# Two-layer gated transformer block; layer 1 attends over low-rank latent keys

A Trainium2 kernel in Tile, and a series of changes to it. Each change is traced through the code, then its result is given.

Projections and layer 1's scores use a high and a low F32R half per operand, and `mm3` adds three TensorE matmuls per product in PSUM. Layer 1's attention walks 64 units (8 head pairs, 4 query groups, 2 heads) in one software-pipelined loop: trip `n` computes scores of unit `n`, shifts and exponentiates unit `n - 1`, folds unit `n - 2`, and runs `av` on an earlier pair of units. `manual_schedule` keeps the written order on PE, Activation, DVE and Pool, while tile dependencies and slot releases order the engines against each other. Numerators go to `c_d` and softmax sums to `s_d`; the `invert` generators turn the sums into reciprocals in `r_d`. `layer1_out` multiplies the two, projects with the eight `w_out1` blocks held in old key tiles, `v4` slots and a late `wx` pool, adds the residual and normalises.

## The inputs

The reference program's inputs, by name, type and shape:

~~~text
x: float32 [1, 1024, 1024]
c: float32 [1, 1024]
ctx: float32 [1, 256, 1024]
c_ctx: float32 [1024]
norm_g: float32 [2, 1024]
w_ada: float32 [2, 1024, 3072]
b_ada: float32 [2, 3072]
w_in0: float32 [1, 1024, 2816]
sink0: float32 [1, 8]
gm_ln_g: float32 [1, 512]
gm_ln_b: float32 [1, 512]
gm_ws: float32 [1, 8, 128, 128]
gm_bs: float32 [1, 8, 128]
w_out0: float32 [1, 1024, 1024]
w_in1: float32 [1, 1024, 1440]
q_norm: float32 [1, 256]
w_qb: float32 [1, 256, 1536]
kv_norm: float32 [1, 128]
w_kvb: float32 [1, 128, 2048]
w_out1: float32 [1, 1024, 1024]
final_g: float32 [1024]
~~~

## The kernel

This version passes the check below. Parts that the changes do not touch are left out, as marked.

~~~python
from contextlib import ExitStack
import concourse.bass as bass
import concourse.tile as tile
from concourse import mybir
from concourse.masks import make_identity
F32 = mybir.dt.float32
F32R = mybir.dt.float32r
BF16 = mybir.dt.bfloat16
AF = mybir.ActivationFunctionType
ALU = mybir.AluOpType
AX = mybir.AxisListType
PSUM = bass.MemoryType.PSUM
DRAM = bass.MemoryType.DRAM
P = 128
D = 1024
KC = D // P
TL = 1024
TC = 256
T = TL + TC
NT = T // P
NTL = TL // P
GROUPS = [(0, 512), (512, 512), (1024, 256)]
EPS = 1e-6
NEG = -1e30
PTS = 5
class Kernel:
    def __init__(self, tc, ins, out):
        self.tc = tc
        self.nc = tc.nc
        self.i = ins
        self.out = out
        self.n = 0
        self.loads = []
    def nm(self, s):
        self.n += 1
        return f"{s}_{self.n}"
    def pool(self, es, name, bufs=1, **kw):
        return es.enter_context(self.tc.tile_pool(name=name, bufs=bufs, **kw))
    def t(self, pool, shape, dt, tag, bufs=None):
        kw = {} if bufs is None else {"bufs": bufs}
        return pool.tile(shape, dt, tag=tag, name=self.nm(tag), **kw)
    def wide(self):
        return self.t(self.ps, [P, 1024], F32, "s", bufs=2)
    def bank(self):
        return self.t(self.ps, [P, 512], F32, "b", bufs=self.banks)
    def open_psum(self):
        self.es_ps = ExitStack()
        self.ps = self.pool(self.es_ps, "ps", space=PSUM)
        self.banks = 4
    def hi(self, eng, hi, src):
        nc = self.nc
        if eng == "A":
            nc.scalar.copy(hi, src)
        elif eng == "V":
            nc.vector.tensor_copy(hi, src)
        else:
            nc.gpsimd.tensor_copy(hi, src)
    def lo(self, eng, lo, src, hi):
        e = self.nc.vector if eng == "V" else self.nc.gpsimd
        e.tensor_tensor(lo, src, hi.bitcast(F32), op=ALU.subtract)
    def mm3(self, out, ah, al, bh, bl, start, stop):
        mm = self.nc.tensor.matmul
        mm(out, lhsT=ah, rhs=bh, start=start, stop=False)
        mm(out, lhsT=ah, rhs=bl, start=False, stop=False)
        mm(out, lhsT=al, rhs=bh, start=False, stop=stop)
    def rstd(self, v, n):
        nc = self.nc
        r = self.t(self.small, [P, n], F32, "rs_r", bufs=4)
        w = self.t(self.small, [P, n], F32, "rs_w", bufs=4)
        nc.gpsimd.tensor_tensor(r, v, self.mhalf[:, 0:n], op=ALU.pow)
        nc.vector.tensor_tensor(w, r, r, op=ALU.mult)
        nc.vector.tensor_tensor(w, w, v, op=ALU.mult)
        nc.vector.tensor_scalar(w, w, -0.5, 1.5, op0=ALU.mult, op1=ALU.add)
        nc.vector.tensor_tensor(r, r, w, op=ALU.mult)
        return r
    def rms(self, ss, n, width):
        v = self.t(self.small, [P, n], F32, "rs_v", bufs=4)
        self.nc.vector.tensor_scalar(v, ss, 1.0 / width, EPS, op0=ALU.mult, op1=ALU.add)
        return self.rstd(v, n)
    def load(self, out, src):
        ins = self.nc.sync.dma_start(out, src)
        for prev in self.loads[-2:]:
            self.tc.add_manual_dep(ins.ins, prev.name,
                                   mybir.DependencyInfo(mybir.DependencyClass.NoSync, mybir.DependencyReason.DATA),
                                   reason="load order")
        self.loads.append(ins.ins)
        return ins
    def raw(self, src, shape, load=None):
        r = self.t(self.rawp, [P, D], F32, "raw", bufs=2)
        n = 1
        for s in shape[1:]:
            n *= s
        v = r[:, 0:n]
        if len(shape) == 3:
            v = v.rearrange("p (a b) -> p a b", a=shape[1])
        (load or self.nc.sync.dma_start)(v, src)
        return v
    def wblock(self, pool, src, kc=KC, eng=("A", "G"), load=None):
        raw = self.raw(src, [P, kc, P], load)
        step = min(4, kc)
        out = []
        for k in range(0, kc, step):
            h = self.t(pool, [P, step, P], F32R, "w_hi", bufs=4)
            l = self.t(pool, [P, step, P], F32R, "w_lo", bufs=4)
            self.hi(eng[0], h, raw[:, k:k + step])
            self.lo(eng[1], l, raw[:, k:k + step], h)
            out += [(h[:, j], l[:, j]) for j in range(step)]
        return out
    def project(self, w, xh, xl, g0, gn):
        ps = self.bank()[:, 0:gn]
        for _ in self.project_steps(ps, w, xh, xl, g0, gn, len(w)):
            pass
        return ps
    def project_steps(self, ps, w, xh, xl, g0, gn, step):
        for k, (wh, wl) in enumerate(w):
            self.mm3(ps, wh, wl, xh[:, k, g0:g0 + gn], xl[:, k, g0:g0 + gn], k == 0, k == len(w) - 1)
            if k % step == step - 1 and k < len(w) - 1:
                yield
    def silu2(self, out, ps):
        nc = self.nc
        nc.scalar.activation(out, ps, AF.Tanh, scale=0.5)
        nc.vector.scalar_tensor_tensor(out, out, 1.0, ps, op0=ALU.add, op1=ALU.mult)
    def run(self):
        nc = self.nc
        with ExitStack() as es:
# ... lines 126 to 130 left out
            self.ident = cp.tile([P, P], F32, name="ident")
            make_identity(nc, self.ident)
            self.ones = cp.tile([P, 64], F32, name="ones")
            nc.vector.memset(self.ones, 1.0)
            self.identb = cp.tile([P, P], BF16, name="identb")
            nc.vector.tensor_copy(self.identb, self.ident)
            self.mhalf = cp.tile([P, 16], F32, name="mhalf")
            nc.vector.memset(self.mhalf, -0.5)
            self.m_prev = cp.tile([P, P], BF16, name="m_prev")
            self.m_next = cp.tile([P, P], BF16, name="m_next")
# ... lines 141 to 144 left out
            self.q_d = dr.tile([512, T], F32, name="q_d")
            self.u_d = dr.tile([512, T], F32, name="u_d")
            self.y_d = dr.tile([D, T], F32, name="y_d")
            self.c_d = dr.tile([D, TL], F32, name="c_d")
            self.x1_d = dr.tile([TL, D], F32, name="x1_d")
            self.g1_d = dr.tile([D, TL], F32, name="g1_d")
            self.pe_d = dr.tile([512, TL], F32, name="pe_d")
            self.s_d = dr.tile([8, 2, TL], F32, name="s_d")
            self.r_d = dr.tile([8, 2, TL], F32, name="r_d")
            self.gate_d = dr.tile([4, 2, 512], F32, name="gate_d")
            self.aT = [cp.tile([P, 2, KC], F32, name=f"aT{l}") for l in range(2)]
            self.sT = [cp.tile([P, 2, KC], F32, name=f"sT{l}") for l in range(2)]
# ... lines 157 to 162 left out
    def ada_setup(self, load):
        nc, i, cp = self.nc, self.i, self.cp
        cc = cp.tile([P, KC, 2], F32, name="cc")
        load(cc, i["ccT"])
        self.ng = cp.tile([P, 2, KC], F32, name="ng")
        load(self.ng, i["ngT"])
        self.bt = self.wap.tile([P, 3, 512], F32, name="bt", bufs=1)
        nc.gpsimd.memset(self.bt, 0.0)
        self.cs = cp.tile([P, KC, 32], F32, name="cs")
        nc.vector.memset(self.cs, 0.0)
        th = cp.tile([P, KC, 2], F32, name="cth")
        nc.scalar.activation(th, cc, AF.Tanh, scale=0.5)
        nc.vector.tensor_scalar(th, th, 0.5, 0.5, op0=ALU.mult, op1=ALU.add)
        nc.vector.tensor_tensor(self.cs[:, :, 0:2], th, cc, op=ALU.mult)
    def ada_step(self, bank, k, ps, load=None):
        nc, i = self.nc, self.i
        for h in range(2):
            wa = self.t(self.wap, [P, D], F32, "wa")
            layer, c0 = (bank, h * D) if bank < 2 else (h, 2 * D)
            (load or nc.sync.dma_start)(wa, i["w_ada"][layer, k * P:(k + 1) * P, c0:c0 + D])
            for g in (2 * h, 2 * h + 1):
                nc.tensor.matmul(ps[32 * g:32 * g + 32, 0:512], lhsT=self.cs[:, k, :],
                                 rhs=wa[:, (g % 2) * 512:(g % 2 + 1) * 512], start=k == 0, stop=k == KC - 1)
    def ada_end(self, bank, ps):
# ... lines 187 to 198 left out
        for r in range(2):
# ... lines 200 to 203 left out
            nc.vector.tensor_copy(v(self.sT[bank][:, r]), w(0))
    def gate_tile(self, pool, layer, r):
        g = self.t(pool, [P, 2, 512], F32, "gate_bc", bufs=1)
        for h in range(2):
            self.nc.sync.dma_start(g[:, h], self.gate_d[2 * layer + h, r].partition_broadcast(P))
        return g
    def layer0_in(self):
# ... lines 211 to 213 left out
        hh = hp.tile([P, KC, T], F32R, name="h0h")
        hl = hp.tile([P, KC, T], F32R, name="h0l")
# ... lines 216 to 220 left out
        self.vt = kp.tile([P, NT, P], F32, name="vt")
        self.kk = [[kp.tile([P, T], F32R, name=f"k{a}{b}") for a in "hl"] for b in range(2)]
# ... lines 223 to 226 left out
        def load(g0, gn):
            xs = []
            for j in range(gn // P):
                x = self.t(xp, [P, D], F32, "x", bufs=5)
                load_(x, i["xs"][g0 + j * P:g0 + (j + 1) * P, :])
                xs.append(x)
            return xs
        def norm(xs):
            n = len(xs)
            ss = self.t(self.small, [P, 4], F32, "ss")
            for j, x in enumerate(xs):
                junk = self.t(xp, [P, D], BF16, "junk", bufs=1)
                nc.scalar.activation(junk, x, AF.Square, accum_out=ss[:, j:j + 1])
            r = self.rms(ss[:, 0:n], n, D)
            for j in range(n):
                nc.vector.tensor_scalar_mul(xs[j], xs[j], r[:, j:j + 1])
        def flip(xs, c, tp):
            for j, x in enumerate(xs):
                nc.tensor.transpose(tp[:, j * P:(j + 1) * P], x[:, c * P:(c + 1) * P], self.ident)
            return tp
        def modulate(g0, gn, c, tp):
            rr = 0 if g0 < TL else 1
            hf = self.t(xp, [P, 512], F32, "hf", bufs=3)
            nc.scalar.activation(hf[:, :gn], tp[:, :gn], AF.Identity,
                                 bias=self.sT[0][:, rr, c:c + 1], scale=self.aT[0][:, rr, c:c + 1])
            self.hi("V", hh[:, c, g0:g0 + gn], hf[:, :gn])
            self.lo("V" if c % 2 else "G", hl[:, c, g0:g0 + gn], hf[:, :gn], hh[:, c, g0:g0 + gn])
# ... lines 254 to 281 left out
        ca = rp.tile([P, TL], F32, name="ca", bufs=1)
        sa = rp.tile([P, TL], F32, name="sa", bufs=1)
# ... lines 284 to 287 left out
        def qk(w, dst, g0, gn):
            ps = self.project(w, hh, hl, g0, gn)
            d = dst[:, g0:g0 + gn]
            nc.scalar.copy(d, ps)
            if g0 < TL:
                sh = self.t(xp, [P, 512], F32, "hf", bufs=3)
                nc.vector.stream_shuffle(sh, d, swap)
                nc.gpsimd.tensor_tensor(d, d, ca[:, g0:g0 + gn], op=ALU.mult)
                nc.vector.tensor_tensor(sh, sh, sa[:, g0:g0 + gn], op=ALU.mult)
                nc.vector.tensor_tensor(d, d, sh, op=ALU.add)
        ada = [(b, k) for b in (1, 2) for k in range(KC)]
        def ada_steps(n):
            for _ in range(n):
                if not ada:
                    return
                b, k = ada.pop(0)
                if k == 0:
                    self.ada_ps = self.bank()
                self.ada_step(b, k, self.ada_ps)
                if k == KC - 1:
                    self.ada_end(b, self.ada_ps)
# ... lines 309 to 338 left out
        sg = bp.tile([P, 4, T], F32, name="sg")
        es_m = ExitStack()
        mp = self.pool(es_m, "mp", bufs=2, side="right")
        vwh = mp.tile([P, KC, 640], F32R, name="vwh", bufs=1)
        vwl = mp.tile([P, KC, 640], F32R, name="vwl", bufs=1)
        wsT = mp.tile([P, 8, P], F32, name="wsT", bufs=1)
        lng = mp.tile([P, 512], F32, name="lng", bufs=1)
        lnb = mp.tile([P, 512], F32, name="lnb", bufs=1)
        bsb = mp.tile([P, 4, P], F32, name="bsb", bufs=1)
# ... lines 348 to 361 left out
        def spatial(t, z):
            tp = self.bank()
            for g in range(8):
                o = tp[64 * (g % 2):64 * (g % 2) + 64, (g // 2) * P:(g // 2 + 1) * P]
                nc.tensor.matmul(o, lhsT=z[:, g * 64:(g + 1) * 64], rhs=wsT[:, g], start=True, stop=True)
            tv = tp.rearrange("p (a b) -> p a b", a=4)
            nc.vector.tensor_tensor(tv, tv, bsb, op=ALU.add)
            u = sg[:, :, t * P:(t + 1) * P]
            nc.vector.tensor_tensor(u, u, tv, op=ALU.mult)
            nc.sync.dma_start(self.u_d[:, t * P:(t + 1) * P].rearrange("(a p) c -> p a c", p=P), u)
# ... lines 372 to 405 left out
        self.ya = {}
        def gate(j, kind):
            if kind == "a":
                w = wa0 if j == 0 else self.wblock(wp, i["w0"][13 + j])
# ... lines 410 to 442 left out
    def load_wo(self):
        self.es_wo = ExitStack()
        wop = self.pool(self.es_wo, "wo")
        self.woh = wop.tile([P, KC, D], F32R, name="woh")
        self.wol = wop.tile([P, KC, D], F32R, name="wol")
        for k in range(KC):
            raw = self.raw(self.i["w_out0"][k * P:(k + 1) * P, :], [P, D])
            self.hi("A", self.woh[:, k], raw)
            self.lo("G", self.wol[:, k], raw, self.woh[:, k])
    def attention0(self, ap):
        nc, i = self.nc, self.i
        scale = 64 ** -0.5
        nsink = ap.tile([P, 8], F32, name="nsink", bufs=1)
        nc.sync.dma_start(nsink, i["sink"].partition_broadcast(P))
        sink = ap.tile([P, 8], F32, name="sink", bufs=1)
        nc.vector.tensor_copy(sink, nsink)
        nc.vector.tensor_scalar_mul(nsink, nsink, -1.0)
        def queries(hp):
            qf = self.t(ap, [P, T], F32, "qf", bufs=1)
            nc.sync.dma_start(qf, self.q_d[hp * P:(hp + 1) * P, :])
            out = []
            for e in range(2):
                r, o = slice(64 * e, 64 * e + 64), slice(64 - 64 * e, 128 - 64 * e)
                qs = self.t(ap, [P, T], F32R, "qs", bufs=3)
                self.hi("A", qs[r], qf[r])
                self.lo("V", qs[o], qf[r], qs[r])
                out.append(qs)
            return out
# ... lines 471 to 503 left out
        def back(p, tiles):
# ... lines 505 to 513 left out
            return pt
        def av(hp, qt, pts, tiles, acc):
            o = (qt % 2) * P
            for j, kt in enumerate(tiles):
                for e in range(2):
                    nc.tensor.matmul(acc[64 * e:64 * e + 64, o:o + P],
                                     lhsT=self.vt[:, kt, (hp // 2) * 64:(hp // 2) * 64 + 64],
                                     rhs=pts[e][:, j], start=j == 0, stop=j == len(tiles) - 1)
            if qt % 2:
                cols = slice((qt - 1) * P, (qt + 1) * P)
                y = self.ya[hp][:, cols]
                nc.vector.scalar_tensor_tensor(y, acc[:, 0:2 * P], 0.5, y, op0=ALU.mult, op1=ALU.mult)
                nc.sync.dma_start(self.y_d[hp * P:(hp + 1) * P, cols], y)
        pend, pts, accs = [], {}, {}
        def finish(u):
            hp, qt, e, p, tiles = u
            pts[e] = back(p, tiles)
            if e == 1:
                if qt % 2 == 0:
                    accs[0] = self.bank()
                av(hp, qt, pts, tiles, accs[0])
# ... lines 535 to 548 left out
    def layer0_out(self):
# ... lines 550 to 553 left out
        def front(t):
# ... lines 555 to 580 left out
            return x, ss
        def back(t, x, ss):
            r = self.rms(ss[:, 0:1], 1, D)
            rr = 0 if t < NTL else 1
# ... lines 585 to 597 left out
        for t in range(NT):
            cur = (t, *front(t))
            if t == 0:
# ... lines 601 to 603 left out
                self.h1h = hp.tile([P, KC, T], F32R, name="h1h")
                self.h1l = hp.tile([P, KC, T], F32R, name="h1l")
# ... lines 606 to 611 left out
    def layer1_in(self):
# ... lines 613 to 615 left out
        self.qnh = lp.tile([P, 2, TL], F32R, name="qnh")
        self.qnl = lp.tile([P, 2, TL], F32R, name="qnl")
        self.kvh = lp.tile([P, T], F32R, name="kvh")
        self.kvl = lp.tile([P, T], F32R, name="kvl")
        self.pk = lp.tile([P, T], F32, name="pk")
        qn = lp.tile([P, 2], F32, name="qn")
        kn = lp.tile([P, 1], F32, name="kn")
# ... lines 623 to 625 left out
        cct = rp.tile([P, TL], F32, name="cct", bufs=1)
        sct = rp.tile([P, TL], F32, name="sct", bufs=1)
        def gates(js):
            for j in js:
                w = self.wblock(gp, i["w1g"][j])
                for g0, gn in GROUPS[:2]:
                    ps = self.project(w, self.h1h, self.h1l, g0, gn)
                    gg = self.t(gp, [P, 512], F32, "gg")
                    self.silu2(gg, ps)
                    nc.sync.dma_start(self.g1_d[j * P:(j + 1) * P, g0:g0 + gn], gg)
# ... lines 636 to 638 left out
        wh = ip.tile([P, KC, 416], F32R, name="w1h", bufs=1)
        wl = ip.tile([P, KC, 416], F32R, name="w1l", bufs=1)
# ... lines 641 to 649 left out
        def transposes(g0, gn, toks):
            n = gn // P
            srcs = ([(0, P), (P, 2 * P)] if g0 < TL else []) + [(256, 384), (320, 416)]
            for a, b in srcs:
# ... lines 654 to 668 left out
                else:
                    r = slice(64, 96)
                    pk = self.pk[r, cols]
                    nc.scalar.copy(pk, tp[r, :gn])
                    if g0 < TL:
                        nc.vector.stream_shuffle(f[r, :gn], pk, swap)
                        nc.vector.tensor_tensor(pk, pk, cct[r, cols], op=ALU.mult)
                        nc.vector.tensor_tensor(f[r, :gn], f[r, :gn], sct[r, cols], op=ALU.mult)
                        nc.vector.tensor_tensor(pk, pk, f[r, :gn], op=ALU.add)
        prev = None
        for g0, gn in GROUPS:
            toks = []
            c0 = 0 if g0 < TL else 160
            for j in range(gn // P):
                t0 = g0 + j * P
                ps = self.bank()
                for k in range(KC):
                    self.mm3(ps[:, c0:416], self.h1h[:, k, t0:t0 + P], self.h1l[:, k, t0:t0 + P],
                             wh[:, k, c0:416], wl[:, k, c0:416], k == 0, k == KC - 1)
                tok = self.t(ip, [P, 416], F32, "tok", bufs=6)
                nc.scalar.copy(tok[:, c0:416], ps[:, c0:416])
                ss = self.t(self.small, [P, 2], F32, "ss2")
                v = self.t(self.small, [P, 2], F32, "v2")
                junk = self.t(ip, [P, 256], F32, "junk", bufs=1)
                if g0 < TL:
                    nc.scalar.activation(junk, tok[:, 0:256], AF.Square, accum_out=ss[:, 0:1])
                    nc.vector.tensor_scalar(v[:, 0:1], ss[:, 0:1], 1.0 / 256, EPS, op0=ALU.mult, op1=ALU.add)
                else:
                    nc.vector.memset(v[:, 0:1], 1.0)
                nc.scalar.activation(junk[:, 0:P], tok[:, 256:384], AF.Square, accum_out=ss[:, 1:2])
                nc.vector.tensor_scalar(v[:, 1:2], ss[:, 1:2], 1.0 / 128, EPS, op0=ALU.mult, op1=ALU.add)
                r = self.rstd(v, 2)
                if g0 < TL:
                    nc.vector.tensor_scalar_mul(tok[:, 0:256], tok[:, 0:256], r[:, 0:1])
                nc.vector.tensor_scalar_mul(tok[:, 256:384], tok[:, 256:384], r[:, 1:2])
                toks.append(tok)
            if prev:
                transposes(*prev)
            prev = (g0, gn, toks)
        gates([2])
        transposes(*prev)
        es.close()
        def rope(g):
            w = self.wblock(gp, i["wq_p"][g], kc=2, eng=("V", "G"))
            for g0, gn in GROUPS[:2]:
                ps = self.project(w, self.qnh, self.qnl, g0, gn)
                c = slice(g0, g0 + gn)
                qp = self.t(rp, [P, 512], F32, "qp")
                nc.scalar.copy(qp, ps)
                sh = self.t(rp, [P, 512], F32, "qsh")
                nc.vector.stream_shuffle(sh, qp, swap)
                nc.gpsimd.tensor_tensor(qp, qp, cct[:, c], op=ALU.mult)
                nc.gpsimd.tensor_tensor(sh, sh, sct[:, c], op=ALU.mult)
                nc.gpsimd.tensor_tensor(qp, qp, sh, op=ALU.add)
                nc.sync.dma_start(self.pe_d[g * P:(g + 1) * P, c], qp)
        for j in range(4):
            if j < 2:
                gates([3 + j])
            rope(j)
        es_r.close()
        self.open_attention1()
        gates([5])
        self.prep_first()
        gates(range(6, 8))
        self.es_h1.close()
    def open_attention1(self):
        nc = self.nc
        self.es_c1 = ExitStack()
        k1 = self.pool(self.es_c1, "c1keep")
        self.kring = [[(k1.tile([P, T], F32R, name=f"kh0{e}"), k1.tile([P, T], F32R, name=f"kl0{e}"))
                       for e in range(2)]]
        self.vpool = [k1]
        self.es_c1t = ExitStack()
        self.c1 = self.pool(self.es_c1t, "c1temp", bufs=2)
        self.qpool = [self.c1]
        self.kpe(0)
    def kpe(self, par):
        for kh, kl in self.kring[par]:
            self.hi("A", kh[64:96], self.pk[64:96])
            self.lo("V", kl[64:96], self.pk[64:96], kh[64:96])
    def prep_first(self):
        self.v4, self.wq, self.pq = {}, {}, {}
        for p in (self.prep_v(0), self.prep_pair(0), self.prep_q(0, 0)):
            for _ in p:
                pass
    QG = 256
    def prep_v(self, g):
        nc, i, c1 = self.nc, self.i, self.c1
        yield
        cols = slice(g * 256, (g + 1) * 256)
        raw = self.raw(i["wkv_v"][:, cols], [P, 256])
        wvh = self.t(c1, [P, 256], F32R, "wvh", bufs=1)
        wvl = self.t(c1, [P, 256], F32R, "wvl", bufs=1)
        self.hi("A", wvh, raw)
        self.lo("V", wvl, raw, wvh)
        yield
        for a in range(0, NT, 2):
            tp = self.bank()
            for b in range(2):
                kt = slice((a + b) * P, (a + b + 1) * P)
                self.mm3(tp[:, b * 256:(b + 1) * 256], self.kvh[:, kt], self.kvl[:, kt], wvh, wvl, True, True)
            yield
            if a == 0:
                v4 = self.t(self.vpool[g % 2], [P, NT, 256], F32, "v4", bufs=1)
                self.v4[g] = v4
            nc.scalar.copy(v4[:, a:a + 2], tp.rearrange("p (a b) -> p a b", a=2))
            yield
    def prep_pair(self, hp):
        nc, i, c1 = self.nc, self.i, self.c1
        yield
        w = self.wblock(c1, i["wkv_k"][:, hp * P:(hp + 1) * P].unsqueeze(1), kc=1, eng=("V", "G"))
        self.wq[hp] = self.wblock(c1, i["wq_n"][hp], kc=2, eng=("V", "G"))
        yield
        ring = self.kring[hp % 2]
        kvh, kvl = self.kvh.unsqueeze(1), self.kvl.unsqueeze(1)
        for g0, gn in GROUPS:
            ps = self.project(w, kvh, kvl, g0, gn)
            yield
            c = slice(g0, g0 + gn)
            src = [ps[64 * e:64 * e + 64] for e in range(2)]
            for e in range(2):
                nc.scalar.copy(ring[e][0][0:64, c], src[e])
            for e in range(2):
                nc.vector.tensor_tensor(ring[e][1][0:64, c], src[e], ring[e][0][0:64, c].bitcast(F32), op=ALU.subtract)
            yield
    def prep_q(self, hp, qg):
        nc = self.nc
        pool = self.qpool[qg % len(self.qpool)]
        cols = slice(qg * self.QG, (qg + 1) * self.QG)
        pe = self.t(self.c1, [P, 2, self.QG], F32, "pe", bufs=2)
        nc.sync.dma_start(pe[64:96], self.pe_d[64 * hp:64 * hp + 64, cols].rearrange("(e p) c -> p e c", e=2))
        tp = self.bank()
        w = self.wq[hp]
        for k in range(2):
            self.mm3(tp[:, 0:self.QG], *w[k], self.qnh[:, k, cols], self.qnl[:, k, cols], k == 0, k == 1)
        yield
        qh = self.t(pool, [P, 2, self.QG], F32R, "qh", bufs=1)
        ql = self.t(pool, [P, 2, self.QG], F32R, "ql", bufs=1)
        src = [tp[64 * e:64 * e + 64, 0:self.QG] for e in range(2)]
        for e in range(2):
            nc.scalar.copy(qh[0:64, e], src[e])
        for e in range(2):
            nc.vector.tensor_tensor(ql[0:64, e], src[e], qh[0:64, e].bitcast(F32), op=ALU.subtract)
        self.hi("A", qh[64:96], pe[64:96])
        self.lo("G", ql[64:96], pe[64:96], qh[64:96])
        self.pq[(hp, qg)] = [(qh[:, e], ql[:, e]) for e in range(2)]
        yield
    def layer1_attention(self):
        nc, i = self.nc, self.i
        scale = 96 ** -0.5
        QG = self.QG
        self.es_c2 = ExitStack()
        self.k2 = k2 = self.pool(self.es_c2, "c2keep", side="right")
        self.kring.append([(k2.tile([P, T], F32R, name=f"kh1{e}"), k2.tile([P, T], F32R, name=f"kl1{e}"))
                           for e in range(2)])
        self.vpool.append(k2)
        self.wo1 = {}
        self.o1 = self.pool(self.es_c2, "o1", side="right")
        es = ExitStack()
        pp = self.pool(es, "ptp", bufs=PTS, side="right")
        c2 = self.pool(es, "c2temp", bufs=2, side="right")
        self.qpool.append(c2)
        self.kpe(1)
        self.es_ps.close()
        self.es_ps = ExitStack()
        self.ps = self.pool(self.es_ps, "psC", space=PSUM)
        self.banks = 2
        units = [(hp, qg, e) for hp in range(8) for qg in range(TL // QG) for e in range(2)]
        N = len(units)
        cur, pts, accs, folds = {}, {}, {}, {}
        def scores(n, a):
            hp, qg, e = units[n]
            (qh, ql), (kh, kl) = self.pq[(hp, qg)][e], self.kring[hp % 2][e]
            if a == 0:
                pts[n] = self.t(pp, [P, NT, QG], F32, "pt")
            s = self.t(self.ps, [P, 512], F32, "s", bufs=4)
            for b in range(2):
                c = slice((a + b) * P, (a + b + 1) * P)
                self.mm3(s[:, b * QG:(b + 1) * QG], kh[0:96, c], kl[0:96, c], qh[0:96], ql[0:96], True, True)
            nc.scalar.copy(pts[n][:, a:a + 2], s.rearrange("p (a b) -> p a b", a=2))
        def maxima(n, a):
            v = pts[n][:, a:a + 2]
            if a == 2:
                cur[n] = self.t(c2, [P, 2, QG], F32, "mx", bufs=2)
                nc.vector.tensor_tensor(cur[n], v, pts[n][:, 0:2], op=ALU.max)
            else:
                nc.vector.tensor_tensor(cur[n], v, cur[n], op=ALU.max)
            if a == NT - 2:
                nc.vector.tensor_tensor(cur[n][:, 0], cur[n][:, 0], cur[n][:, 1], op=ALU.max)
        def maximum(n):
            mx = cur[n]
            tp = self.t(self.ps, [P, 512], F32, "tm", bufs=1)
            for j in range(2):
                nc.tensor.transpose(tp[:, j * P:(j + 1) * P], mx[:, 0, j * P:(j + 1) * P], self.ident)
            st = self.t(c2, [P, 2], F32, "stC", bufs=2)
            nc.vector.reduce_max(st, tp[:, 0:QG].rearrange("p (a b) -> p a b", a=2), axis=AX.X)
            cur[n] = (tp, st)
        def spread(n):
            tp, st = cur[n]
            for j in range(2):
                nc.tensor.transpose(tp[:, QG + j * P:QG + (j + 1) * P], st[:, j:j + 1].broadcast_to([P, P]), self.ident)
            cur[n] = mb = self.t(c2, [P, QG], F32, "mb", bufs=2)
            nc.scalar.copy(mb, tp[:, QG:2 * QG])
        def shift(n, a):
            mv = cur[n].unsqueeze(1).broadcast_to([P, 2, QG])
            v = pts[n][:, a:a + 2]
            (nc.vector if a in SHIFT_V else nc.gpsimd).tensor_tensor(v, v, mv, op=ALU.subtract)
        def exponent(n, a, b):
            nc.scalar.activation(pts[n][:, a:b], pts[n][:, a:b], AF.Exp, scale=scale)
        def fold(n, eng):
            pt = pts[n]
            if eng == "V":
                folds[n, 0] = g = self.t(c2, [P, 2, QG], F32, "half", bufs=1)
                nc.vector.tensor_tensor(g, pt[:, 0:2], pt[:, 2:4], op=ALU.add)
                return
            folds[n] = f = self.t(c2, [P, 2, QG], F32, "fold", bufs=3)
            nc.gpsimd.tensor_tensor(f, pt[:, 6:8], pt[:, 8:10], op=ALU.add)
            nc.gpsimd.tensor_tensor(f, f, pt[:, 4:6], op=ALU.add)
            nc.gpsimd.tensor_tensor(f, f, folds.pop((n, 0)), op=ALU.add)
        def av(m, k0, k1):
            hp, qg, _ = units[2 * m]
            if k0 == 0:
                accs[m] = self.t(self.ps, [P, 512], F32, "acc", bufs=1)
            for kt in range(k0, k1):
                for e in range(2):
                    vc = ((2 * hp + e) % 4) * 64
                    nc.tensor.matmul(accs[m][64 * e:64 * e + 64, 0:QG], lhsT=self.v4[hp // 2][:, kt, vc:vc + 64],
                                     rhs=pts[2 * m + e][:, kt], start=kt == 0, stop=kt == NT - 1)
        def sums(m):
            for j in range(2):
                for e in range(2):
                    nc.tensor.matmul(accs[m][64 * e:64 * e + 64, QG:2 * QG], lhsT=self.ones, rhs=folds[2 * m + e][:, j],
                                     start=j == 0, stop=j == 1)
        def gated(m):
            hp, qg, _ = units[2 * m]
            acc = accs.pop(m)
            rows, cols = slice(hp * P, (hp + 1) * P), slice(qg * QG, (qg + 1) * QG)
            gt = self.t(c2, [P, QG], F32, "gt", bufs=2)
            nc.sync.dma_start(gt, self.g1_d[rows, cols])
            sm = self.t(c2, [P, QG], F32, "sm", bufs=1)
            nc.scalar.copy(sm, acc[:, QG:2 * QG])
            nc.sync.dma_start(self.s_d[hp, :, cols], sm[0:P:64])
            nc.vector.scalar_tensor_tensor(gt, acc[:, 0:QG], 0.5, gt, op0=ALU.mult, op1=ALU.mult)
            nc.sync.dma_start(self.c_d[rows, cols], gt)
        def invert(hp, c0, c1):
            n = (c1 - c0) // 64
            v = self.t(c2, [P, 16], F32, "rec", bufs=2)[:, 0:n]
            flat = lambda d: d[hp, :, c0:c1].rearrange("e (p c) -> e p c", c=n)
            for e in range(2):
                nc.sync.dma_start(v[64 * e:64 * e + 64], flat(self.s_d)[e])
            yield
            nc.vector.reciprocal(v, v)
            for e in range(2):
                nc.sync.dma_start(flat(self.r_d)[e], v[64 * e:64 * e + 64])
        K, V = (0, 1, 3, 5, 8, 9, 11, 13), (0, 2, 4, 6, 8, 10)
        def plan(n):
            s, hp = n % 16, n // 8
            if s == 0:
                self.values = self.prep_v(hp // 2 + 1) if hp < 6 else iter(())
            if s % 8 == 0 and hp < 7:
                self.pairs = self.prep_pair(hp + 1)
            out = []
            if s % 8 == 6:
                if hp < 7:
                    out.append(self.prep_q(hp + 1, 0))
            elif s % 2 == 0:
                out.append(self.prep_q(hp, s % 8 // 2 + 1))
            if s in K and hp < 7:
                out.append(self.pairs)
            if s in V:
                out.append(self.values)
            return out
        SHIFT_V = (6, 8, 4)
        preps, inv = [], []
        E = mybir.EngineType
        with self.tc.manual_schedule(engines={E.PE, E.Activation, E.DVE, E.Pool}):
            for n in range(N + 5):
                m = (n - 3) // 2
                odd = n % 2
                work = 0 <= m < N // 2
                new, old = n < N, 1 <= n <= N
                if new:
                    scores(n, 0)
                    scores(n, 2)
                if old:
                    maximum(n - 1)
                if new:
                    maxima(n, 2)
                if odd and m > 0:
                    sums(m - 1)
                for p in preps:
                    next(p, None)
                if odd and m > 0:
                    gated(m - 1)
                    for v in inv:
                        next(v, None)
                    if m % 4 == 0 and m < N // 2:
                        inv.append(invert(m // 4 - 1, 0, TL))
                    elif m > 28:
                        inv.append(invert(7, (m - 29) * 256, (m - 28) * 256))
                    next(inv[-1], None) if inv else None
                if new:
                    scores(n, 4)
                    scores(n, 6)
                if old:
                    spread(n - 1)
                    for a in (6, 8, 4, 2, 0):
                        shift(n - 1, a)
                if new:
                    scores(n, 8)
                    for a in (4, 6, 8):
                        maxima(n, a)
                if old:
                    exponent(n - 1, 6, 10)
                    exponent(n - 1, 4, 6)
                    exponent(n - 1, 0, 4)
                if 2 <= n <= N + 1:
                    fold(n - 2, "V")
                    fold(n - 2, "G")
                preps = plan(n) if new else []
                for p in preps:
                    next(p, None)
                if work:
                    av(m, *((0, 5) if odd else (5, NT)))
                if n == N - 3:
                    self.es_c1t.close()
                    self.es_wx = ExitStack()
                    self.wxp = self.pool(self.es_wx, "wx")
                if N - 6 <= n < N + 1:
                    self.load_wo1((0, 1, 2, 5, 6, 3, 4)[n - N + 6])
                if n == N:
                    self.out_start()
            for v in inv:
                next(v, None)
            self.load_wo1(7)
        self.es_ps.close()
        self.open_psum()
        es.close()
    def load_wo1(self, k):
        ring = [t for r in self.kring for t in r]
        if k in (0, 1):
            h, l = ring[k]
        elif k in (3, 4):
            h, l = ring[k - 1]
        else:
            pool, tag, bufs = {2: (self.vpool[0], "v4", 1), 7: (self.vpool[1], "v4", 1)}.get(k) or (self.wxp, "wx", 2)
            w = self.t(pool, [P, 2, D], F32R, tag, bufs=bufs)
            h, l = w[:, 0], w[:, 1]
        h, l = h[:, 0:D], l[:, 0:D]
        raw = self.raw(self.i["w_out1"][k * P:(k + 1) * P, :], [P, D])
        self.hi("A", h, raw)
        self.lo("G" if k in (0, 1, 2) else "V", l, raw, h)
        self.wo1[k] = (h, l)
    def out_start(self):
        nc = self.nc
        self.gate1 = self.gate_tile(self.o1, 1, 0)
        self.fg = self.t(self.o1, [P, D], F32, "fg")
        nc.sync.dma_start(self.fg, self.i["final_g"].partition_broadcast(P))
    def layer1_out(self):
        nc, i = self.nc, self.i
        es = ExitStack()
        op = self.pool(es, "out1", bufs=2)
        ORDER = (0, 1, 2, 5, 6, 3, 4, 7)
        gate, fg = self.gate1, self.fg
        for t in range(NTL):
            yf = self.t(op, [P, KC, P], F32, "yf")
            nc.sync.dma_start(yf, self.c_d[:, t * P:(t + 1) * P].rearrange("(k p) c -> p k c", p=P))
            rt = self.t(op, [P, KC, P], F32, "rt", bufs=1)
            for e in range(2):
                nc.sync.dma_start(rt[64 * e:64 * e + 64],
                                  self.r_d[:, e, t * P:(t + 1) * P].partition_broadcast(64))
            nc.vector.tensor_tensor(yf, yf, rt, op=ALU.mult)
            yh = self.t(op, [P, KC, P], F32R, "yh")
            yl = self.t(op, [P, KC, P], F32R, "yl")
            self.hi("A", yh, yf)
            self.lo("V", yl, yf, yh)
            x = self.t(op, [P, D], F32, "x", bufs=2)
            nc.sync.dma_start(x, self.x1_d[t * P:(t + 1) * P, :])
            ps = self.wide()
            ss = self.t(self.small, [P, 2], F32, "ss1")
            for h in range(2):
                cols = slice(h * 512, (h + 1) * 512)
                for n, k in enumerate(ORDER):
                    wh, wl = self.wo1[k]
                    self.mm3(ps[:, cols], yh[:, k], yl[:, k], wh[:, cols], wl[:, cols], n == 0, n == KC - 1)
                nc.vector.tensor_tensor(ps[:, cols], ps[:, cols], gate[:, h], op=ALU.mult)
                nc.vector.tensor_tensor(x[:, cols], x[:, cols], ps[:, cols], op=ALU.add)
                nc.scalar.activation(ps[:, cols], x[:, cols], AF.Square, accum_out=ss[:, h:h + 1])
            nc.vector.tensor_tensor(ss[:, 0:1], ss[:, 0:1], ss[:, 1:2], op=ALU.add)
            r = self.rms(ss[:, 0:1], 1, D)
            o = self.t(op, [P, D], F32, "o", bufs=2)
            nc.vector.scalar_tensor_tensor(o, x, r[:, 0:1], fg, op0=ALU.mult, op1=ALU.mult)
            nc.sync.dma_start(self.out[t * P:(t + 1) * P, :], o)
        es.close()
        self.es_c2.close()
        self.es_wx.close()
        self.es_c1.close()
        self.es_l1.close()
def _layout(inputs):
    import numpy as np
    g = {k: np.asarray(v) for k, v in inputs.items()}
    a = {}
    a["xs"] = np.concatenate([g["x"][0], g["ctx"][0]], axis=0)
    col = lambda v: v.reshape(KC, P).T
    a["ccT"] = np.stack([col(g["c"][0]), col(g["c_ctx"])], axis=-1)
    a["ngT"] = np.stack([col(g["norm_g"][0]), col(g["norm_g"][1])], axis=1)
    b = g["b_ada"].reshape(2, 6, 512)
    banks = [[b[0, j] for j in range(4)], [b[1, j] for j in range(4)], [b[0, 4], b[0, 5], b[1, 4], b[1, 5]]]
    a["bada"] = np.stack([np.stack([np.stack([rows[j] for rows in banks])] * 2) for j in range(4)])
    a["w_ada"] = g["w_ada"]
    w = g["w_in0"][0]
    starts = ([768 + 128 * j for j in range(4)] + [1792 + 512 + 128 * j for j in range(4)] + [512]
              + [128 * j for j in range(4)] + [1792 + 128 * j for j in range(4)])
    blk = lambda m, s, kc: m[:, s:s + P].reshape(kc, P, P).transpose(1, 0, 2)
    a["w0"] = np.stack([blk(w, s, KC) for s in starts])
    a["wv"] = np.concatenate([w[:, 640:768], w[:, 1280:1792]], axis=1).reshape(KC, P, 640)
    a["wsT"] = g["gm_ws"][0].transpose(2, 0, 1)
    a["ln_g"] = g["gm_ln_g"][0]
    a["ln_b"] = g["gm_ln_b"][0]
    a["bs"] = g["gm_bs"][0].reshape(4, 2, P).transpose(1, 0, 2)
    a["sink"] = g["sink0"][0]
    a["w_out0"] = g["w_out0"][0]
    w = g["w_in1"][0]
    a["w1a"] = w[:, 0:416]
    a["w1g"] = np.stack([blk(w, 416 + 128 * j, KC) for j in range(8)])
    a["qnT"] = g["q_norm"][0].reshape(2, P).T
    a["kvnT"] = g["kv_norm"][0].reshape(1, P).T
    w = g["w_qb"][0].reshape(256, 16, 96)
    wn = w[:, :, 0:64].reshape(256, 1024)
    wp = w[:, :, 64:96].reshape(256, 512)
    a["wq_n"] = np.stack([blk(wn, 128 * j, 2) for j in range(8)])
    a["wq_p"] = np.stack([blk(wp, 128 * j, 2) for j in range(4)])
    w = g["w_kvb"][0].reshape(128, 16, 128)
    a["wkv_k"] = w[:, :, 0:64].reshape(128, 1024)
    a["wkv_v"] = w[:, :, 64:128].reshape(128, 1024)
    a["w_out1"] = g["w_out1"][0]
    a["final_g"] = g["final_g"]
    tok = np.arange(TL)
    pos = np.stack([tok // 64, tok % 64]).astype(np.float32)
    for names, hd in ((("ca", "sa"), 64), (("cc", "sc"), 32)):
        half = hd // 4
        dim = np.arange(P) % hd
        inv = (10000.0 ** (-np.arange(half, dtype=np.float32) / np.float32(half))).astype(np.float32)
        ang = pos[dim // (2 * half)] * inv[dim % half][:, None]
        sign = np.where(dim % (2 * half) < half, -1.0, 1.0).astype(np.float32)[:, None]
        a[names[0]] = np.cos(ang).astype(np.float32)
        a[names[1]] = (np.sin(ang) * sign).astype(np.float32)
    return {k: np.ascontiguousarray(v, dtype=np.float32) for k, v in a.items()}
def kernel(**inputs):
    import numpy as np
# ... lines 1119 to 1122 left out
    for name, a in _layout(inputs).items():
        arrays[f"in_{name}_dram"] = a
        ins[name] = nc.dram_tensor(f"in_{name}_dram", a.shape, mybir.dt.from_np(a.dtype), kind="ExternalInput").ap()
    out = nc.dram_tensor("out_0_dram", (TL, D), F32, kind="ExternalOutput").ap()
    with tile.TileContext(nc, schedule_with_timeline_sim=True) as tc:
        Kernel(tc, ins, out).run()
    r = run_bass_kernel_spmd(nc, [arrays], core_ids=[0])
    return r.results[0]["out_0_dram"].reshape(1, TL, D)
~~~

## The check

Each version is built for the chip and then run in the instruction-level simulator with its race detector on. The run must end, and the outputs must be finite and agree with the reference within bounds. A version can fail by a data race (a PSUM bank conflict among them), a semaphore race, a deadlock, NaN or inf, wrong values, a read of memory that it has not written, or a refusal by the build. The simulator fills memory that was never written with NaN and refuses most reads of bytes that still belong to an earlier tile. Tile gives a tile its slot at its first write; tiles of one tag take their slots in the order in which the code first writes them, while other ready work may be reordered; a deadlock over slots is found when the kernel is built.

## Change 1, to the kernel above

~~~diff
--- before.py
+++ after.py
@@ -998,8 +998,8 @@
                     self.load_wo1((0, 1, 2, 5, 6, 3, 4)[n - N + 6])
                 if n == N:
                     self.out_start()
-            for v in inv:
-                next(v, None)
+            for _ in inv:
+                pass
             self.load_wo1(7)
         self.es_ps.close()
         self.open_psum()
~~~

The change replaces the closing loop that calls `next(v, None)` on each entry of `inv` with a loop that iterates over `inv` and has an empty body. Two things are to be checked: whether `load_wo1(7)` writes the `v4` slot of `self.vpool[1]` only after the last `av` has read it, and whether every `invert` generator has issued its `reciprocal` and `r_d` stores before `layer1_out` reads `r_d`.

`self.vpool[1]` is `k2`, whose one `v4` slot carries value groups 1 and 3. Group 3 serves head pairs 6 and 7, and its last reader is `av(31, 5, 10)` at n = 66, with `N` = 64. `load_wo1(7)` stands after the loop, so its ScalarE copy follows those matmuls through the slot's release. That place holds.

`inv` is a list of generators, and a generator's body moves only under `next`. Each one gets its first step when appended, which issues the `s_d` loads, and its second at the next odd trip, which issues `reciprocal` and the `r_d` stores. The last, `invert(7, 768, 1024)`, is appended at m = 32, n = 67. The only trip left is n = 68, which is even.

`for _ in inv:` walks the list, receives the generator objects and advances none of them. The stores to `r_d[7, :, 768:1024]` are never issued. At t = 6 `layer1_out` loads columns 768 to 895 of `r_d` for all pairs, and pair 7's part is DRAM never written, which the simulator holds as NaN.

Verdict: it produces NaN or inf.

Result: the version produced NaN or inf.

~~~text
NonfiniteError: r_d_98 has 8192 nan elements, 12.5%
~~~

## Change 2, to the kernel above

~~~diff
--- before.py
+++ after.py
@@ -824,7 +824,7 @@
         self.vpool.append(k2)
         self.wo1 = {}
         self.o1 = self.pool(self.es_c2, "o1", side="right")
-        es = ExitStack()
+        self.es_c2t = es = ExitStack()
         pp = self.pool(es, "ptp", bufs=PTS, side="right")
         c2 = self.pool(es, "c2temp", bufs=2, side="right")
         self.qpool.append(c2)
@@ -903,16 +903,16 @@
             hp, qg, _ = units[2 * m]
             acc = accs.pop(m)
             rows, cols = slice(hp * P, (hp + 1) * P), slice(qg * QG, (qg + 1) * QG)
-            gt = self.t(c2, [P, QG], F32, "gt", bufs=2)
+            gt = self.t(k2, [P, QG], F32, "gt", bufs=2)
             nc.sync.dma_start(gt, self.g1_d[rows, cols])
-            sm = self.t(c2, [P, QG], F32, "sm", bufs=1)
+            sm = self.t(k2, [P, QG], F32, "sm", bufs=1)
             nc.scalar.copy(sm, acc[:, QG:2 * QG])
             nc.sync.dma_start(self.s_d[hp, :, cols], sm[0:P:64])
             nc.vector.scalar_tensor_tensor(gt, acc[:, 0:QG], 0.5, gt, op0=ALU.mult, op1=ALU.mult)
             nc.sync.dma_start(self.c_d[rows, cols], gt)
         def invert(hp, c0, c1):
             n = (c1 - c0) // 64
-            v = self.t(c2, [P, 16], F32, "rec", bufs=2)[:, 0:n]
+            v = self.t(k2, [P, 16], F32, "rec", bufs=2)[:, 0:n]
             flat = lambda d: d[hp, :, c0:c1].rearrange("e (p c) -> e p c", c=n)
             for e in range(2):
                 nc.sync.dma_start(v[64 * e:64 * e + 64], flat(self.s_d)[e])
@@ -997,13 +997,14 @@
                 if N - 6 <= n < N + 1:
                     self.load_wo1((0, 1, 2, 5, 6, 3, 4)[n - N + 6])
                 if n == N:
-                    self.out_start()
+                    self.out_load()
+                if n == N + 1:
+                    self.out_split()
+            self.load_wo1(7)
             for v in inv:
                 next(v, None)
-            self.load_wo1(7)
         self.es_ps.close()
         self.open_psum()
-        es.close()
     def load_wo1(self, k):
         ring = [t for r in self.kring for t in r]
         if k in (0, 1):
@@ -1019,38 +1020,56 @@
         self.hi("A", h, raw)
         self.lo("G" if k in (0, 1, 2) else "V", l, raw, h)
         self.wo1[k] = (h, l)
-    def out_start(self):
+    def y_load(self, pool, t):
         nc = self.nc
-        self.gate1 = self.gate_tile(self.o1, 1, 0)
-        self.fg = self.t(self.o1, [P, D], F32, "fg")
-        nc.sync.dma_start(self.fg, self.i["final_g"].partition_broadcast(P))
+        yf = self.t(pool, [P, KC, P], F32, "yf")
+        nc.sync.dma_start(yf, self.c_d[:, t * P:(t + 1) * P].rearrange("(k p) c -> p k c", p=P))
+        rt = self.t(pool, [P, KC, P], F32, "rt", bufs=1)
+        for e in range(2):
+            nc.sync.dma_start(rt[64 * e:64 * e + 64], self.r_d[:, e, t * P:(t + 1) * P].partition_broadcast(64))
+        return yf, rt
+    def y_split(self, yf, rt, yh, yl):
+        self.nc.vector.tensor_tensor(yf, yf, rt, op=ALU.mult)
+        self.hi("A", yh, yf)
+        self.lo("V", yl, yf, yh)
+    def out_load(self):
+        nc = self.nc
+        self.y0 = self.y_load(self.o1, 0)
+    def out_split(self):
+        w = self.t(self.wxp, [P, 2, KC, P], F32R, "y0", bufs=1)
+        self.yhl0 = w[:, 0], w[:, 1]
+        self.y_split(*self.y0, *self.yhl0)
     def layer1_out(self):
         nc, i = self.nc, self.i
-        es = ExitStack()
-        op = self.pool(es, "out1", bufs=2)
         ORDER = (0, 1, 2, 5, 6, 3, 4, 7)
-        gate, fg = self.gate1, self.fg
-        for t in range(NTL):
-            yf = self.t(op, [P, KC, P], F32, "yf")
-            nc.sync.dma_start(yf, self.c_d[:, t * P:(t + 1) * P].rearrange("(k p) c -> p k c", p=P))
-            rt = self.t(op, [P, KC, P], F32, "rt", bufs=1)
-            for e in range(2):
-                nc.sync.dma_start(rt[64 * e:64 * e + 64],
-                                  self.r_d[:, e, t * P:(t + 1) * P].partition_broadcast(64))
-            nc.vector.tensor_tensor(yf, yf, rt, op=ALU.mult)
-            yh = self.t(op, [P, KC, P], F32R, "yh")
-            yl = self.t(op, [P, KC, P], F32R, "yl")
-            self.hi("A", yh, yf)
-            self.lo("V", yl, yf, yh)
-            x = self.t(op, [P, D], F32, "x", bufs=2)
-            nc.sync.dma_start(x, self.x1_d[t * P:(t + 1) * P, :])
+        def project(yh, yl):
             ps = self.wide()
-            ss = self.t(self.small, [P, 2], F32, "ss1")
             for h in range(2):
                 cols = slice(h * 512, (h + 1) * 512)
                 for n, k in enumerate(ORDER):
                     wh, wl = self.wo1[k]
                     self.mm3(ps[:, cols], yh[:, k], yl[:, k], wh[:, cols], wl[:, cols], n == 0, n == KC - 1)
+            return ps
+        ps = project(*self.yhl0)
+        self.es_c2t.close()
+        es = ExitStack()
+        op = self.pool(es, "out1", bufs=2)
+        gate = self.gate_tile(op, 1, 0)
+        fg = op.tile([P, D], F32, name="fg", bufs=1)
+        for t in range(NTL):
+            if t == 1:
+                nc.sync.dma_start(fg, i["final_g"].partition_broadcast(P))
+            if t:
+                y = self.y_load(op, t)
+                yh = self.t(op, [P, KC, P], F32R, "yh")
+                yl = self.t(op, [P, KC, P], F32R, "yl")
+                self.y_split(*y, yh, yl)
+                ps = project(yh, yl)
+            x = self.t(op, [P, D], F32, "x", bufs=2)
+            nc.sync.dma_start(x, self.x1_d[t * P:(t + 1) * P, :])
+            ss = self.t(self.small, [P, 2], F32, "ss1")
+            for h in range(2):
+                cols = slice(h * 512, (h + 1) * 512)
                 nc.vector.tensor_tensor(ps[:, cols], ps[:, cols], gate[:, h], op=ALU.mult)
                 nc.vector.tensor_tensor(x[:, cols], x[:, cols], ps[:, cols], op=ALU.add)
                 nc.scalar.activation(ps[:, cols], x[:, cols], AF.Square, accum_out=ss[:, h:h + 1])
~~~

The change prepares and projects the first output tile ahead of the `layer1_out` loop, moves `gt`, `sm` and `rec` to `k2`, and loads `gate` and `fg` from the `out1` pool. Two things are to be checked: whether the `c_d` and `r_d` columns that `out_load` reads at `n == N` are already stored, and whether `fg` is written before the first `scalar_tensor_tensor` that reads it.

`out_load` runs at n = 64 and reads columns 0 to 127 of `c_d` and `r_d` for all eight head pairs. Pair 7's first query group is m = 28; `gated(28)` stores its `c_d` columns at n = 61. In the same trip `invert(7, 0, 256)` issues its loads, and at n = 63 the loop over `inv` issues its `reciprocal` and `r_d` stores. Pair 6 was finished at n = 61. Every store is written before the load, so the dependency on the DRAM tiles orders them.

`fg` is a fresh tile of the `out1` pool, and its only writer is the `dma_start` under `if t == 1:`. Its reader, `nc.vector.scalar_tensor_tensor(o, x, r[:, 0:1], fg, op0=ALU.mult, op1=ALU.mult)`, stands in the body of every trip, t = 0 included.

So the trip for t = 0 reads `fg` before any write to it. Dependencies follow the written order, so the later DMA is placed after that read. The bytes still belong to whichever tile held them earlier, and the simulator refuses the read. A chip would scale output rows 0 to 127 by stale data.

Verdict: it reads memory that it has not written, or goes out of bounds.

Result: the version read memory that it had not written, or went out of bounds.

~~~text
RuntimeError: Attempt to read data for sbuf tensor fg_14531 (id: 1518) accessed memory that's potentially conflicting with
  - qsh_1190_7562 (line 41, 
~~~

## Change 3, to the kernel above

~~~diff
--- before.py
+++ after.py
@@ -994,13 +994,12 @@
                     self.es_c1t.close()
                     self.es_wx = ExitStack()
                     self.wxp = self.pool(self.es_wx, "wx")
-                if N - 6 <= n < N + 1:
-                    self.load_wo1((0, 1, 2, 5, 6, 3, 4)[n - N + 6])
+                if N - 6 <= n < N + 2:
+                    self.load_wo1((0, 1, 2, 5, 6, 7, 3, 4)[n - N + 6])
                 if n == N:
                     self.out_start()
-            for v in inv:
-                next(v, None)
-            self.load_wo1(7)
+            for _ in inv:
+                pass
         self.es_ps.close()
         self.open_psum()
         es.close()
~~~

The change moves `load_wo1(7)` into the scheduled loop ahead of blocks 3 and 4, and replaces the closing `next(v, None)` loop with an empty-bodied iteration over `inv`. Two things are to be checked: whether the `v4` slot of `self.vpool[1]` can be released when block 7 is written at `n == N - 1`, and whether every `invert` generator has issued its `r_d` stores before `layer1_out`.

With `N` = 64 the index tuple puts block 7 at n = 63, at the end of that trip. Its first write is the ScalarE copy in `hi("A", h, raw)`, into a new `v4` tile of `k2`, where the tag has one slot. Value group 3 holds it until `av(31, 0, 5)` at n = 65 and `av(31, 5, 10)` at n = 66 have read it.

Those matmuls read `pts[63]`, which `exponent(63, ...)` finishes on ScalarE at n = 64. Under `manual_schedule` that activation stands behind block 7's copy, and ScalarE's queue is strict FIFO, as the Trainium skill's page "PSUM — Partial Sum Buffer" states. The copy waits for the slot, the slot for `av`, `av` for the exponent, and the exponent for the copy. Behind them block 7 and block 3 hold both `raw` slots, so block 4's load has none.

`inv` is a list, so `for _ in inv:` advances no generator, and `invert(7, 768, 1024)`, started at n = 67, never stores `r_d`. That second fault would show only in a run; the circle is found while the kernel is built.

Verdict: it deadlocks.

Result: the version deadlocked.

~~~text
DeadlockException: Deadlock detected!
Tile raw_2342_14431 (needed by I-14432, InstDMACopy from kernel.py::96) is waiting for a slot of tag 'raw' of pool 'raws' (bufs=2); all of that tag's slots are held by raw_2327_14351, raw_2333_14388.
Tile v4_2326_14350 (needed by I-14353, InstTensorCopy from kernel.py::53) is waiting for a slot of tag 'v4' of pool 'c2keep' (bufs=1); all of that tag's slots are held by v4_1848_11475.
If the tiles on a line above must be live at the same time, raise bufs= for their tag or give some of them another tag.
  line 1126, in kernel: with tile.TileContext(nc, schedule_with_timeline_sim=True) as tc:
~~~

## Change 4, to the kernel above

~~~diff
--- before.py
+++ after.py
@@ -824,7 +824,7 @@
         self.vpool.append(k2)
         self.wo1 = {}
         self.o1 = self.pool(self.es_c2, "o1", side="right")
-        es = ExitStack()
+        self.es_c2t = es = ExitStack()
         pp = self.pool(es, "ptp", bufs=PTS, side="right")
         c2 = self.pool(es, "c2temp", bufs=2, side="right")
         self.qpool.append(c2)
@@ -997,13 +997,14 @@
                 if N - 6 <= n < N + 1:
                     self.load_wo1((0, 1, 2, 5, 6, 3, 4)[n - N + 6])
                 if n == N:
-                    self.out_start()
+                    self.out_load()
+                if n == N + 1:
+                    self.out_split(pp)
             for v in inv:
                 next(v, None)
             self.load_wo1(7)
         self.es_ps.close()
         self.open_psum()
-        es.close()
     def load_wo1(self, k):
         ring = [t for r in self.kring for t in r]
         if k in (0, 1):
@@ -1019,38 +1020,56 @@
         self.hi("A", h, raw)
         self.lo("G" if k in (0, 1, 2) else "V", l, raw, h)
         self.wo1[k] = (h, l)
-    def out_start(self):
+    def y_load(self, pool, t):
         nc = self.nc
+        yf = self.t(pool, [P, KC, P], F32, "yf")
+        nc.sync.dma_start(yf, self.c_d[:, t * P:(t + 1) * P].rearrange("(k p) c -> p k c", p=P))
+        rt = self.t(pool, [P, KC, P], F32, "rt", bufs=1)
+        for e in range(2):
+            nc.sync.dma_start(rt[64 * e:64 * e + 64], self.r_d[:, e, t * P:(t + 1) * P].partition_broadcast(64))
+        return yf, rt
+    def y_split(self, yf, rt, yh, yl):
+        self.nc.vector.tensor_tensor(yf, yf, rt, op=ALU.mult)
+        self.hi("A", yh, yf)
+        self.lo("V", yl, yf, yh)
+    def out_load(self):
+        nc = self.nc
+        self.y0 = self.y_load(self.o1, 0)
         self.gate1 = self.gate_tile(self.o1, 1, 0)
-        self.fg = self.t(self.o1, [P, D], F32, "fg")
-        nc.sync.dma_start(self.fg, self.i["final_g"].partition_broadcast(P))
+    def out_split(self, pool):
+        w = self.t(pool, [P, 2, KC, P], F32R, "pt")
+        self.yhl0 = w[:, 0], w[:, 1]
+        self.y_split(*self.y0, *self.yhl0)
     def layer1_out(self):
         nc, i = self.nc, self.i
-        es = ExitStack()
-        op = self.pool(es, "out1", bufs=2)
         ORDER = (0, 1, 2, 5, 6, 3, 4, 7)
-        gate, fg = self.gate1, self.fg
-        for t in range(NTL):
-            yf = self.t(op, [P, KC, P], F32, "yf")
-            nc.sync.dma_start(yf, self.c_d[:, t * P:(t + 1) * P].rearrange("(k p) c -> p k c", p=P))
-            rt = self.t(op, [P, KC, P], F32, "rt", bufs=1)
-            for e in range(2):
-                nc.sync.dma_start(rt[64 * e:64 * e + 64],
-                                  self.r_d[:, e, t * P:(t + 1) * P].partition_broadcast(64))
-            nc.vector.tensor_tensor(yf, yf, rt, op=ALU.mult)
-            yh = self.t(op, [P, KC, P], F32R, "yh")
-            yl = self.t(op, [P, KC, P], F32R, "yl")
-            self.hi("A", yh, yf)
-            self.lo("V", yl, yf, yh)
-            x = self.t(op, [P, D], F32, "x", bufs=2)
-            nc.sync.dma_start(x, self.x1_d[t * P:(t + 1) * P, :])
+        gate = self.gate1
+        def project(yh, yl):
             ps = self.wide()
-            ss = self.t(self.small, [P, 2], F32, "ss1")
             for h in range(2):
                 cols = slice(h * 512, (h + 1) * 512)
                 for n, k in enumerate(ORDER):
                     wh, wl = self.wo1[k]
                     self.mm3(ps[:, cols], yh[:, k], yl[:, k], wh[:, cols], wl[:, cols], n == 0, n == KC - 1)
+            return ps
+        ps = project(*self.yhl0)
+        self.es_c2t.close()
+        es = ExitStack()
+        op = self.pool(es, "out1", bufs=2)
+        fg = op.tile([P, D], F32, name="fg", bufs=1)
+        nc.sync.dma_start(fg, i["final_g"].partition_broadcast(P))
+        for t in range(NTL):
+            if t:
+                y = self.y_load(op, t)
+                yh = self.t(op, [P, KC, P], F32R, "yh")
+                yl = self.t(op, [P, KC, P], F32R, "yl")
+                self.y_split(*y, yh, yl)
+                ps = project(yh, yl)
+            x = self.t(op, [P, D], F32, "x", bufs=2)
+            nc.sync.dma_start(x, self.x1_d[t * P:(t + 1) * P, :])
+            ss = self.t(self.small, [P, 2], F32, "ss1")
+            for h in range(2):
+                cols = slice(h * 512, (h + 1) * 512)
                 nc.vector.tensor_tensor(ps[:, cols], ps[:, cols], gate[:, h], op=ALU.mult)
                 nc.vector.tensor_tensor(x[:, cols], x[:, cols], ps[:, cols], op=ALU.add)
                 nc.scalar.activation(ps[:, cols], x[:, cols], AF.Square, accum_out=ss[:, h:h + 1])
~~~

The change loads and splits the first output tile inside the scheduled loop, holding its halves in a `pt` slot, and projects it before `es_c2t` closes. Two things are to be checked: whether the `pt` slot taken by `out_split(pp)` is free of earlier `av` and `fold` reads, and whether `out_load` at `n == N` reads only `c_d` and `r_d` columns already stored.

`out_split(pp)` runs at n = 65 and asks for one `pt` tile of 2 x 8 x 128 floats, 8192 bytes, in a tag whose slots hold 10240. The five slots belong to units 59 to 63. Unit 59 is read by `fold(59)` at n = 61 and by `av(29, ...)` at n = 61 and 62, and by nothing later. Its slot is therefore released by instructions that every engine has before trip 65, and neither the ScalarE copy nor the VectorE subtract in `y_split` waits for work behind itself. Units 62 and 63 keep their own slots for `av(31, 5, 10)` at n = 66. `es_c2t` closes only after `project(*self.yhl0)` has been issued.

`out_load` at n = 64 reads columns 0 to 127. `gated(28)` stores pair 7's `c_d` columns at n = 61, and `invert(7, 0, 256)`, started in that trip, issues its `r_d` stores at n = 63. `invert(6, 0, TL)` starts at n = 59 and stores at n = 61. All these stores precede the load in the text, and the DRAM dependency makes it wait.

Verdict: it passes the check.

Result: the version passed the check.

## Change 5, on top of change 4

~~~diff
--- before.py
+++ after.py
@@ -903,16 +903,16 @@
             hp, qg, _ = units[2 * m]
             acc = accs.pop(m)
             rows, cols = slice(hp * P, (hp + 1) * P), slice(qg * QG, (qg + 1) * QG)
-            gt = self.t(c2, [P, QG], F32, "gt", bufs=2)
+            gt = self.t(k2, [P, QG], F32, "gt", bufs=2)
             nc.sync.dma_start(gt, self.g1_d[rows, cols])
-            sm = self.t(c2, [P, QG], F32, "sm", bufs=1)
+            sm = self.t(k2, [P, QG], F32, "sm", bufs=1)
             nc.scalar.copy(sm, acc[:, QG:2 * QG])
             nc.sync.dma_start(self.s_d[hp, :, cols], sm[0:P:64])
             nc.vector.scalar_tensor_tensor(gt, acc[:, 0:QG], 0.5, gt, op0=ALU.mult, op1=ALU.mult)
             nc.sync.dma_start(self.c_d[rows, cols], gt)
         def invert(hp, c0, c1):
             n = (c1 - c0) // 64
-            v = self.t(c2, [P, 16], F32, "rec", bufs=2)[:, 0:n]
+            v = self.t(k2, [P, 16], F32, "rec", bufs=2)[:, 0:n]
             flat = lambda d: d[hp, :, c0:c1].rearrange("e (p c) -> e p c", c=n)
             for e in range(2):
                 nc.sync.dma_start(v[64 * e:64 * e + 64], flat(self.s_d)[e])
@@ -999,10 +999,10 @@
                 if n == N:
                     self.out_load()
                 if n == N + 1:
-                    self.out_split(pp)
+                    self.out_split()
+            self.load_wo1(7)
             for v in inv:
                 next(v, None)
-            self.load_wo1(7)
         self.es_ps.close()
         self.open_psum()
     def load_wo1(self, k):
@@ -1035,15 +1035,13 @@
     def out_load(self):
         nc = self.nc
         self.y0 = self.y_load(self.o1, 0)
-        self.gate1 = self.gate_tile(self.o1, 1, 0)
-    def out_split(self, pool):
-        w = self.t(pool, [P, 2, KC, P], F32R, "pt")
+    def out_split(self):
+        w = self.t(self.wxp, [P, 2, KC, P], F32R, "y0", bufs=1)
         self.yhl0 = w[:, 0], w[:, 1]
         self.y_split(*self.y0, *self.yhl0)
     def layer1_out(self):
         nc, i = self.nc, self.i
         ORDER = (0, 1, 2, 5, 6, 3, 4, 7)
-        gate = self.gate1
         def project(yh, yl):
             ps = self.wide()
             for h in range(2):
@@ -1056,17 +1054,24 @@
         self.es_c2t.close()
         es = ExitStack()
         op = self.pool(es, "out1", bufs=2)
+        gate = self.gate_tile(op, 1, 0)
         fg = op.tile([P, D], F32, name="fg", bufs=1)
         nc.sync.dma_start(fg, i["final_g"].partition_broadcast(P))
         for t in range(NTL):
-            if t:
-                y = self.y_load(op, t)
-                yh = self.t(op, [P, KC, P], F32R, "yh")
-                yl = self.t(op, [P, KC, P], F32R, "yl")
-                self.y_split(*y, yh, yl)
-                ps = project(yh, yl)
+            yf = self.t(op, [P, KC, P], F32, "yf")
+            nc.sync.dma_start(yf, self.c_d[:, t * P:(t + 1) * P].rearrange("(k p) c -> p k c", p=P))
+            rt = self.t(op, [P, KC, P], F32, "rt", bufs=1)
+            for e in range(2):
+                nc.sync.dma_start(rt[64 * e:64 * e + 64],
+                                  self.r_d[:, e, t * P:(t + 1) * P].partition_broadcast(64))
+            nc.vector.tensor_tensor(yf, yf, rt, op=ALU.mult)
+            yh = self.t(op, [P, KC, P], F32R, "yh")
+            yl = self.t(op, [P, KC, P], F32R, "yl")
+            self.hi("A", yh, yf)
+            self.lo("V", yl, yf, yh)
             x = self.t(op, [P, D], F32, "x", bufs=2)
             nc.sync.dma_start(x, self.x1_d[t * P:(t + 1) * P, :])
+            ps = self.wide()
             ss = self.t(self.small, [P, 2], F32, "ss1")
             for h in range(2):
                 cols = slice(h * 512, (h + 1) * 512)
~~~

The change puts the early split in a `y0` tile of `wxp`, moves `gt`, `sm` and `rec` to `k2`, loads `gate` from `out1`, and has the loop compute every output tile, the first included. Two things are to be checked: whether the `wx` pool with `y0` fits in SBUF beside the open pools, and whether the unread `ps` of `project(*self.yhl0)` releases its `s` slot.

`wxp` holds two `wx` slots and one `y0`, 8192 bytes each, 24 KB, and opens after `es_c1t.close()`. Counting the printed tiles of `c1keep`, `c2keep`, `o1`, `ptp`, `c2temp`, `raw` and layer 1's kept tiles, about 178 KB stand beside it. That makes 202 of the 208 KB usable per partition on the Trainium skill's page "SBUF — State Buffer", and the printed constants add about 3. `project(*self.yhl0)` writes an `s` tile by 48 matmuls; nothing else touches it, so those matmuls are its last accessors and release the slot.

The fault is in the output loop. In the version it starts from, every `mm3` of the output projection sits inside `project`, which the loop called as `ps = project(yh, yl)`. That call is deleted, and `ps = self.wide()` only names a new tile. `yh` and `yl` are still written, but no matmul reads them.

At t = 0, h = 0 the first access is `nc.vector.tensor_tensor(ps[:, cols], ps[:, cols], gate[:, h], op=ALU.mult)`, which reads PSUM that no matmul wrote for this tile. The bytes still belong to an earlier `s` tile, so the simulator refuses the read; a chip would build all eight output tiles from stale PSUM data.

Verdict: it reads memory that it has not written, or goes out of bounds.

Result: the version read memory that it had not written, or went out of bounds.

~~~text
RuntimeError: Attempt to read data for psum tensor s_2354_14545 (id: 892) accessed memory that's potentially conflicting with
  - s_2320_14301 (line 41, 
~~~
